# A change to a kernel

A Trainium2 kernel in raw Bass. Each change is traced through the code before it is run; then its result is given, and at the end why.

## The inputs

From the reference program:

~~~python
D_MODEL = 1024
BATCH = 1
SEQ = 1024
DEPTH = 2
GRID_W = 64
CTX_LEN = 256
N_MIXERS = 2
D_RNN = 1024
RG_HEADS = 8
RG_BLOCK = D_RNN // RG_HEADS
RG_CONV = 4
RG_C = 8.0
POOL_WINDOWS = (2, 4, 8, 16)
N_POOL_GROUPS = len(POOL_WINDOWS)
POOL_GROUP = D_MODEL // N_POOL_GROUPS
D_FF = 3 * D_MODEL
FFN_CONV = 3
N_MOD = 6
N_RG_LAYERS = (DEPTH + 1) // 2
N_POOL_LAYERS = DEPTH // 2
EPS = 1e-6
kernel_name = "hybrid_rglru_pool_dit_trunk"
_drawn_inputs = setup_inputs
def setup_inputs(seed: int = 0) -> dict:
    key = jax.random.key(seed)
    ks = iter(jax.random.split(key, 32))
    f32 = jnp.float32
    def nrm(shape, scale):
        return jax.random.normal(next(ks), shape, f32) * scale
    a0 = jax.random.uniform(next(ks), (N_RG_LAYERS, 2, D_RNN), f32, 0.9, 0.999)
    return {
        "x": nrm((BATCH, SEQ, D_MODEL), 1.0),
        "c": nrm((BATCH, D_MODEL), 1.0),
        "ctx": nrm((BATCH, CTX_LEN, D_MODEL), 1.0),
        "c_ctx": nrm((D_MODEL,), 1.0),
        "ada_w": nrm((DEPTH, D_MODEL, N_MOD * D_MODEL), 0.5 * D_MODEL ** -0.5),
        "ada_b": nrm((DEPTH, N_MOD * D_MODEL), 0.01),
        "norm_pre_mix": 1.0 + nrm((DEPTH, D_MODEL), 0.05),
        "norm_post_mix": 1.0 + nrm((DEPTH, D_MODEL), 0.05),
        "norm_pre_ffn": 1.0 + nrm((DEPTH, D_MODEL), 0.05),
        "norm_post_ffn": 1.0 + nrm((DEPTH, D_MODEL), 0.05),
        "rg_w_in": nrm((N_RG_LAYERS, D_MODEL, 2 * D_RNN), D_MODEL ** -0.5),
        "rg_conv_w": nrm((N_RG_LAYERS, RG_CONV, D_RNN), RG_CONV ** -0.5),
        "rg_conv_b": nrm((N_RG_LAYERS, D_RNN), 0.01),
        "rg_gate_a_w": nrm((N_RG_LAYERS, 2, RG_HEADS, RG_BLOCK, RG_BLOCK), RG_BLOCK ** -0.5),
        "rg_gate_a_b": nrm((N_RG_LAYERS, 2, D_RNN), 0.01),
        "rg_gate_x_w": nrm((N_RG_LAYERS, 2, RG_HEADS, RG_BLOCK, RG_BLOCK), RG_BLOCK ** -0.5),
        "rg_gate_x_b": nrm((N_RG_LAYERS, 2, D_RNN), 0.01),
        "rg_lambda": jnp.log(a0) - jnp.log1p(-a0),
        "rg_w_out": nrm((N_RG_LAYERS, D_RNN, D_MODEL), D_RNN ** -0.5),
        "pool_w": nrm((N_POOL_LAYERS, N_POOL_GROUPS, POOL_GROUP, POOL_GROUP), POOL_GROUP ** -0.5),
        "pool_b": nrm((N_POOL_LAYERS, D_MODEL), 0.01),
        "pool_scale": 1.0 + nrm((N_POOL_LAYERS, D_MODEL), 0.1),
        "ffn_w_up": nrm((DEPTH, D_MODEL, 2 * D_FF), D_MODEL ** -0.5),
        "ffn_conv_w": nrm((DEPTH, FFN_CONV, D_FF), FFN_CONV ** -0.5),
        "ffn_conv_b": nrm((DEPTH, D_FF), 0.01),
        "ffn_w_down": nrm((DEPTH, D_FF, D_MODEL), D_FF ** -0.5),
    }
def setup_inputs(seed=0):
    import zlib
    import numpy as np
    out = dict(_drawn_inputs(seed))
    spreads = {}
    factors = {'ctx': 4.244,
     'norm_post_mix': 2.679,
     'norm_post_ffn': 2.917,
     'rg_conv_b': 6.093,
     'rg_gate_a_b': 39.289,
     'rg_gate_x_b': 23.543,
     'pool_b': 8.0,
     'ffn_conv_b': 8.0}
    for name, (base, spread) in spreads.items():
        noise = np.random.default_rng([zlib.crc32(name.encode()), seed]).standard_normal(out[name].shape)
        drawn = base * np.exp(spread * noise) if base else spread * noise
        out[name] = __import__('jax').numpy.asarray(drawn.astype(out[name].dtype))
    for name, factor in factors.items():
        out[name] = (out[name] * factor).astype(out[name].dtype)
    return out
~~~

## The kernel

This version passes the check below. Parts that the changes do not touch are left out, as marked.

~~~python
from contextlib import ExitStack
import concourse.bass as bass
from concourse import mybir
P = 128
D = 1024
T = 1024
NC_ = 256
KT = D // P
HF = 512
NH = 8
FJ = 3 * D // P
GW = 64
# ... lines 13 to 26 left out
BAND_AT = [0]
# ... lines 28 to 33 left out
UP, DN = FJ - 2, FJ - 1
# ... lines 35 to 40 left out
def build_trunk(nc, xT, ctxT, params, ada, wA, wB, wC, gatew, poolw, poolcnt, ident_in, outT):
    with ExitStack() as top:
# ... lines 43 to 46 left out
        def overlay(*plan):
            with ExitStack() as scope:
                out = []
                for n, item in enumerate(plan):
                    if isinstance(item, tuple):
# ... lines 52 to 58 left out
        rawC, S1, rawA = sb("rawC", [P, D]), sb("S1", [P, T]), sb("rawA", [P, D])
# ... lines 60 to 65 left out
        S = [sb("S0", [P, T]), S1]
# ... lines 67 to 93 left out
        T2_hi, T2_lo, T3_hi, T3_lo, T1_hi, T1_lo = overlay(
            64, *((f"T{n}_{part}", [P, KT // 2, HF], F32R) for n in (2, 3, 1) for part in ("hi", "lo")))
# ... lines 96 to 113 left out
        OPS = {"11": (W_hi["A"], W_lo["A"], 0), "12": (W_hi["A"], W_lo["A"], HF),
               "S3": (W_hi["B"], W_lo["B"], 0), "22": (W_hi["B"], W_lo["B"], HF),
               "S1": (So_hi, So_lo, 0), "S2": (So_hi, So_lo, HF), "S4": (So_hi, So_lo, 2 * HF)}
        AGAINST = {"11": (H_hi[:, 0:4, 0:HF], H_lo[:, 0:4, 0:HF]), "12": (H_hi[:, 4:8, 0:HF], H_lo[:, 4:8, 0:HF]),
                   "S4": (H_hi[:, 4:8, HF:T], H_lo[:, 4:8, HF:T]), "22": (T_hi[3], T_lo[3]),
                   "S1": (T_hi[0], T_lo[0]), "S2": (T_hi[1], T_lo[1]), "S3": (T_hi[2], T_lo[2])}
        PE_ORDER = ("11", "12", "S4", "S1", "S2", "S3", "22")
        READY_ORDER = ("11", "12", "S1", "S2", "S4", "S3", "22")
        READY_FIRST = ("S4", "S1", "11", "12", "S2", "S3", "22")
        MADE_ORDER = ("S1", "S2", "S3", "S4")
        ADDED = ("u0", "u2", "u1_part", "u1", "u3", "v1", "v0")
        def step_at(L, j):
            return UP * L + (j - 1)
        def nth(order, name, t):
            return len(order) * t + (order.index(name) + 1 - len(order))
        def done_at(name, t):
            return nth(PE_ORDER, name, t)
        def ready_at(name, t, first=False):
            return nth(READY_FIRST if first else READY_ORDER, name, t)
        def unit_at(s, L, j=0):
            return N_STD + (2 * L + j if s == "A" else L)
        def raw_at(s, L, j=0):
            if isinstance(j, int) and j < 2:
                return N_STD + (FJ * L + j if s == "A" else (FJ - 1) * L)
            return N_STD + (FJ * L + j if s == "A" else (FJ - 1) * L + j - 1)
        def d_count(L, n):
            return n - 8 * (L + 1)
        def made_at(name, t):
            return nth(MADE_ORDER, name, t)
# ... lines 143 to 148 stand in the diff
        pool_w, spare = overlay(128 + FR, ("pool_w", [P, 2, D]), ("spare", [P, 2 * D], F32R))
        cc, cnt_row = overlay(145 + FR, ("cc", [P, 3, len(WINDOWS) * KT]), ("cnt_row", [P, P]))
        cnt3, = overlay(120 + FR, ("cnt3", [P, T]))
        cnt = (raw["C"][:], cnt1[:], Ub[:, 0:T], cnt3[:])
        ps = top.enter_context(nc.psum_tensor("ps", [P, 8, 512], F32))
        AB01, AB23, AB45, AB67 = (ps[:, b:b + 2, :] for b in (0, 2, 4, 6))
        par_full, ctx_full, const_full = sem("par_full"), sem("ctx_full"), sem("const_full")
        x_full = [sem(f"x_full{q}") for q in range(4)]
        x1_full = [sem(f"x1_full{q}") for q in range(4)]
        ada_first_full = [sem(f"ada_first_full{q}") for q in range(5)]
        e_full, e1_full = sem("ada_full"), sem("ada_unit1_full")
        raw_full = {s: sem(f"raw_full_{s}") for s in "ABC"}
        w_hi = {s: sem(f"w_hi_{s}") for s in "ABC"}
        w_ready = {s: sem(f"w_ready_{s}") for s in "ABC"}
        made, op_hi, op_ready, op_done = sem("combined"), sem("op_hi"), sem("op_ready"), sem("op_done")
        t_raw, t_hi, t_lo, t4_lo = sem("t_raw"), sem("t_hi"), sem("t_lo"), sem("t4_lo")
        t1_made, up_added = sem("t1_made"), sem("up_added")
# ... lines 166 to 176 left out
        ada_out, ada_added, coef_ready = sem("ada_out"), sem("ada_added"), sem("coef_ready")
# ... lines 178 to 196 left out
        gelu_done, f_mul, f_hi, f_ready = sem("gelu_done"), sem("f_mul"), sem("f_hi"), sem("f_ready")
# ... lines 198 to 241 left out
        def adds_to(q, h, chain, pairs, tree=0):
            each = {"chain": chain, "tree": pairs + tree, "late": pairs, "acc": 0, "pool": KT - 1}
# ... lines 244 to 269 left out
        def square_cols(q, h, p):
            src, at = square_slot(q, h, p)
            return src[:, at:at + HF]
# ... lines 273 to 291 left out
        def _(sp_):
            def load_raw(s, n):
                if not (isinstance(n, int) and n == 0):
                    sp_.wait_ge(w_ready[s], n)
                if s != "C" and isinstance(n, int) and n >= NH + REPEATED:
                    n -= REPEATED
                sp_.dma_start(raw[s][:], {"A": wA, "B": wB, "C": wC}[s][n]).then_inc(raw_full[s], 16)
            def load_quad(hd):
                if not (isinstance(hd, int) and hd == 0):
# ... lines 301 to 303 left out
            def load_unit(e):
                if isinstance(e, int) and e < 4:
                    sp_.wait_ge(red_made, 4 * NH + (0, 0, 2, 1)[e])
                else:
                    sp_.wait_ge(red_made, 4 * NH + e - 2)
                    if isinstance(e, int) and e == 4:
                        sp_.wait_ge(ada_out, NH + 3)
                dst, full = (E_first, e1_full) if isinstance(e, int) and e in (1, 3) else (E, e_full)
                sp_.dma_start(dst[:], ada[48 + e].rearrange("p (k m) -> p k m", k=KT)).then_inc(full, 16)
            def load_first(g):
                for half in range(2):
                    u = KT * half + 2 * g
                    sp_.dma_start(ada_first[:, g % 3, 2 * half:2 * half + 2], ada[u:u + 2].rearrange("u p c -> p u c"))\
                       .then_inc(ada_first_full[g + half if g == 0 else g + 1], 16)
# ... lines 318 to 385 left out
            def reload_x(L):
                for q in range(2):
                    sp_.wait_ge(x_saved[q], 64 * (L + 1))
                sp_.wait_ge(op_done, done_at("S3", UP * (L + 1)))
# ... lines 390 to 393 left out
            def load_up(L, j):
                n = N_STD - REPEATED + FJ * L + j
                first = isinstance(j, int) and j == 2
                if first:
                    sp_.wait_ge(w_ready["A"], unit_at("A", L, 1) + 1)
                else:
                    sp_.wait_ge(made, made_at("S4", step_at(L, j - 1)))
                    if isinstance(j, int) and j == 3:
                        sp_.wait_ge(op_ready, ready_at("12", step_at(L, 2), True))
# ... lines 403 to 405 left out
                else:
                    sp_.wait_ge(op_ready, ready_at("22", step_at(L, j - 1)))
# ... lines 408 to 411 left out
            def ffn_loads(L, j):
# ... lines 413 to 416 left out
                if not (isinstance(j, int) and j > FJ - 3):
# ... lines 418 to 442 left out
            sp_.wait_ge(ada_out, NH + 1 + FJ)
# ... lines 444 to 461 left out
        def _(pe):
            def product(s, w_cols, pieces, first=True, last=True):
                for w, part in ((W_hi[s], 0), (W_hi[s], 1), (W_lo[s], 0)):
                    for out, hi, lo in pieces:
                        mm = pe.matmul(out, w[:, w_cols:w_cols + P], (hi, lo)[part],
                                       start=first and w is W_hi[s] and part == 0,
# ... lines 468 to 471 left out
            def ada_direct(out):
# ... lines 473 to 477 left out
                mm.then_inc(ada_out, 1)
# ... lines 479 to 483 left out
            def first_pieces(h, order):
                banks = {"A": ps[:, 1:3, :], "B": AB67}
                for s, k in order:
                    if h == 0 and k == 0:
                        pe.wait_ge(w_ready[s], 1)
                    wait_h(pe, 0, h, k)
                    mm = product(s, k * P, [piece(banks[s], H_hi, H_lo, k, h)], k == 0, k == KT - 1)
                    if h and k == KT - 1:
                        mm.then_inc(unit_done[s], 1)
# ... lines 493 to 496 left out
            def ada_columns(n_red, n, out):
# ... lines 498 to 500 left out
                mm.then_inc(ada_out, 1)
            def column_sums(q, h, src, at, first, last):
                for t in range(4):
                    mm = pe.matmul(ps[:, ssq_bank(q, h), 4 * h + t:4 * h + t + 1], src[:, at + t * P:at + t * P + P],
# ... lines 505 to 507 left out
            def square_sums(q, h):
                last, total = square_slot(q, h, KT - 1), square_slot(q, h, 0)
                kind = form(q, h)
                if kind == "chain":
                    end = chain_end(q, h)
                    if q % 2 == 0:
                        for p in range(end, KT):
                            pe.wait_ge(sq_made[h], 8 * q + p + 1)
                            column_sums(q, h, *square_slot(q, h, p), p == end, False)
                    pe.wait_ge(sum_even[h], evens_to(q + 1, h))
                    column_sums(q, h, *total, q == 1 or end == KT, q != 1 or end == KT)
                    if q == 1 and end < KT:
                        pe.wait_ge(sq_made[h], 8 * q + KT)
                        column_sums(q, h, *last, False, True)
                elif kind == "late":
                    for n in range(4):
                        if n < 2:
                            pe.wait_ge((sum_even, sum_odd)[n][h], (evens_to, odds_to)[n](q + 1, h))
                        else:
                            pe.wait_ge(sq_made[h], 8 * q + n + 5)
                        column_sums(q, h, *square_slot(q, h, n if n < 2 else n + 4), n == 0, n == 3)
                elif kind == "pool":
                    pe.wait_ge(sum_odd[h], odds_to(q + 1, h))
                    column_sums(q, h, *total, True, True)
                elif kind == "tree":
                    pe.wait_ge(sum_last[h], trees_to(q + 1, h))
                    column_sums(q, h, *total, True, True)
                else:
                    pe.wait_ge(acc_copied, 1)
                    column_sums(q, h, *total, True, True)
# ... lines 538 to 542 left out
            def spread(q, h):
                pe.wait_ge(rstd_made[h], q + 1)
                for t in range(4):
                    mm = pe.matmul(ps[:, rb_bank(q, h), t * P:t * P + P],
                                   rstd[:, 4 * h + t:4 * h + t + 1].to_broadcast([P, P]), ident[:],
                                   start=True, stop=True)
                mm.then_inc(rb_done[h], 1)
            def norm(q, h):
                square_sums(q, h)
                spread(q, h)
            def ada_rows(g, ks, units=slice(0, 4)):
                n = units.stop - units.start
                out = ps[0:2, 0, units.start * P:units.stop * P].rearrange("v (u m) -> v u m", u=n)
                for k in ks:
                    mm = pe.matmul(out, silu_c[:, k], ada_first[:, g % 3, units, k * P:k * P + P],
                                   start=k == 0, stop=k == KT - 1)
                if units.stop == 4 and KT - 1 in ks:
                    mm.then_inc(rows_done, 1)
            def row_columns(g, copied, made):
                pe.wait_ge(rows_copied, copied)
                if g == 1:
                    pe.wait_ge(first_added, 1)
                for i, u in enumerate(first_units_of(g)):
                    mm = pe.matmul(ps[:, COLS[g], 2 * u:2 * u + 2], ada_row[0:2, i * P:i * P + P], ident[0:2, 0:2],
                                   start=True, stop=True)
                mm.then_inc(made, 1)
            def part_columns(g):
                pe.wait_ge(part_step, 16)
                pe.wait_ge(first_added, 2)
                for i, u in enumerate(first_units_of(g)):
                    for v in range(2):
                        c = 2 * u + v
                        mm = pe.matmul(ps[:, 3, c:c + 1], ada_part[:, v, i], ones[:, 0:1], start=True, stop=True)
                mm.then_inc(ada_cols, 1)
            def pairs(ks):
                return [(s, k) for k in ks for s in "AB"]
            pe.wait_ge(memset_done, 3)
            pe.wait_ge(silu_done, 1)
            for half in range(2):
# ... lines 582 to 617 stand in the diff
            first_pieces(1, [(s, k) for s in "AB" for k in range(5, KT)])
            def head(hd, last=False):
                if not (isinstance(hd, int) and hd == 0):
                    pe.wait_ge(gate_evac, 4 * hd)
                    ada_columns(4 * hd, 4, ps[:, 3, 0:4])
                    pe.wait_ge(g_made, hd)
                    unit("B", hd, AB67)
                pe.wait_ge(gw_full, 16 * hd + 16)
                pe.wait_ge(u_made, hd + 1)
                for gi in range(4):
                    if gi == 0:
                        pe.wait_ge(rec_evac, hd + 1)
                    elif gi == 1:
                        pe.wait_ge(ada_added, hd + 1)
                    else:
# ... lines 633 to 675 left out
            for m in range(KT):
# ... lines 677 to 679 left out
                for k in range(KT):
# ... lines 681 to 685 left out
                    if (m, k) == (1, 3):
                        square_sums(1, 0)
                    if (m, k) == (1, 7):
                        spread(1, 0)
                    if (m, k) == (5, 5):
                        square_sums(2, 0)
                    if (m, k) == (6, 1):
                        spread(2, 0)
                    mm = product(s, k * P, [(ps[:, m % 4], H_hi[:, k, hs(1)], H_lo[:, k, hs(1)])],
                                 k == 0, k == KT - 1)
                mm.then_inc(unit_done[s], 1)
            def down(L, j):
                c = FJ * L + j
                first = isinstance(j, int) and j == 0
                pe.wait_ge(w_ready["C"], DN * L + j + 1)
                pe.wait_ge(f_ready, DN * L + j + 1)
                for m in range(KT):
                    if first:
                        if m == 2:
                            pe.wait_ge(u_evac, 2 * L + 2)
                            if L == 0:
# ... lines 707 to 715 stand in the diff
                    else:
                        pe.wait_ge(d_added, d_count(L, 8 * c + m - 2))
                    b = (0, 4, 2)[m % 3] if first else (4, 0, 6)[m % 3]
                    product("C", m * P, [(ps[:, b + h], F_hi[:, hs(h)], F_lo[:, hs(h)]) for h in range(2)])\
                        .then_inc(d_done, 1)
            def down_last(L):
                c = FJ * (L + 1) - 1
                q = 3 + 4 * L
                bank = (6, 7, 0, 1, 4, 5)
                def half_tile(n, last):
                    h, m = divmod(n, KT)
                    s, hi, lo = ("A", W_hi["B"], W_lo["B"]) if last else ("C", F_hi, F_lo_last)
                    return product(s, m * P, [(ps[:, bank[n % 6]], hi[:, hs(h)], lo[:, hs(h)])], not last, last)
                pe.wait_ge(w_ready["C"], DN * (L + 1))
                pe.wait_ge(f_ready, DN * (L + 1))
                pe.wait_ge(d_added, d_count(L, 8 * (c - 1)))
                pe.wait_ge(up_added, added_at("v1", UP * (L + 1)))
                for n in range(6):
                    if n == 2 and L == 0:
                        pe.wait_ge(ada_added, NH + FJ)
# ... lines 736 to 740 left out
                for n in range(6, 2 * KT):
# ... lines 742 to 748 left out
                    if n == 9:
                        square_sums(q, 0)
                    if n == 11:
                        spread(q, 0)
                square_sums(q, 1)
                if L == 0:
                    add_squares(4, 0, (0, 1))
                spread(q, 1)
            def quarter(name, t, first=False):
                hi, lo, at = OPS[name]
                right = AGAINST[name]
                pe.wait_ge(op_ready, ready_at(name, t, first))
                for k in range(KT // 2):
                    if first and name == "22":
                        pe.wait_ge(t4_lo, 4 * (t // UP) + k + 1)
# ... lines 764 to 770 stand in the diff
            def ffn_step(L, j):
                t, c = step_at(L, j), FJ * L + j
                static = isinstance(j, int)
                first, last = static and j == 2, static and j == FJ - 1
                if not (first and L == 0):
                    pe.wait_ge(up_added, added_at("v0", t - 1))
                if first:
                    pe.wait_ge(d_copied, 8 * L + 6)
                quarter("11", t, first)
# ... lines 780 to 786 stand in the diff
                    pe.wait_ge(ada_added, NH + j)
# ... lines 788 to 798 stand in the diff
            def first_pair(L, h):
                a, b, c = ("A", AB01), ("B", AB45), ("C", AB23)
                joint = 6 if h else 0 if L == 0 else KT
                order = [(u, k) for k in range(joint) for u in (a, b)]
                order += [(u, k) for u in (a, b) for k in range(joint, KT)]
                order += [(c, k) for k in range(KT)]
                for (s, banks), k in order:
                    if k == 0 and s == "C":
                        pe.wait_ge(extra_ready, L + 2)
                        if L == 0:
                            pe.wait_ge(y_evac, 2 * KT)
                    elif k == 0:
                        pe.wait_ge(w_ready[s], unit_at(s, L) + 1)
                    wait_h(pe, 2 + 2 * L, h, k)
                    if (L, h, s) == (0, 0, "A"):
                        if k == 0:
                            pe.wait_ge(y_evac, KT + 5)
                        if k == 3:
                            square_sums(1, 1)
                        if k == 7:
                            spread(1, 1)
                    if (L, h, s, k) == (1, 0, "A", 4):
                        square_sums(5, 1)
                    if (L, h, s, k) == (1, 0, "A", 7):
                        spread(5, 1)
# ... lines 824 to 826 left out
            def ffn(L):
# ... lines 828 to 836 left out
                if L == 0:
                    pe.wait_ge(ada_added, NH + 2)
# ... lines 839 to 853 left out
            def z_tile(i, hook=False):
# ... lines 855 to 859 left out
                for g in range(4):
                    if hook and g == 2:
                        spread(4, 1)
# ... lines 863 to 870 left out
            def window_sums(n):
# ... lines 872 to 890 left out
                for i in tiles:
# ... lines 892 to 894 left out
                    for z in (ZT_hi, ZT_lo):
                        split = z is ZT_hi and r0 < covered < r1
                        for a0, a1 in ((r0, covered), (covered, r1)) if split else ((r0, r1),):
                            at = BAND_AT[g] + (a0 - (2 * i - w // 2 + 1)) * GW
                            mm = pe.matmul(out[:, (a0 - 8 * h) * GW:(a1 - 8 * h) * GW], z[:, i, mt * P:mt * P + P],
                                           band[:, at:at + (a1 - a0) * GW], start=i == tiles[0] and z is ZT_hi,
# ... lines 901 to 910 left out
            square_sums(4, 1)
# ... lines 912 to 914 left out
            for n in range(2 * KT):
                window_sums(n)
                if n == 9:
                    square_sums(5, 0)
                if n == 10:
                    spread(5, 0)
            square_sums(6, 0)
            spread(6, 0)
            ffn(1)
        @block.scalar
        def _(act):
            A = act.activation
            def round_hi(s, n):
                act.wait_ge(raw_full[s], 16 * n + 16)
                if not (isinstance(n, int) and n == 0):
                    act.wait_ge(unit_done[s], n)
                A(W_hi[s][:], raw[s][:], ACT.Copy).then_inc(w_hi[s], 1)
            def round_down(L, j):
                n = DN * L + j
                act.wait_ge(raw_full["C"], 16 * n + 16)
                if not (isinstance(n, int) and n == 0):
                    act.wait_ge(d_done, 8 * (FJ * L + j))
                A(W_hi["C"][:], raw["C"][:], ACT.Copy).then_inc(w_hi["C"], 1)
            def round_op(name, L, j):
                t = step_at(L, j)
                dst, _, at = OPS[name]
                if name in ("S1", "S2", "S4"):
                    act.wait_ge(made, made_at(name, t))
                    src, src_at = So_raw, at
                else:
                    s = "A" if name[0] == "1" else "B"
                    src, src_at = raw[s], at
                    act.wait_ge(raw_full[s], 16 * raw_at(s, L, j) + 16)
                    if name == "S3":
                        act.wait_ge(made, made_at("S3", t))
                    if isinstance(j, int) and j == 2:
# ... lines 951 to 953 left out
                A(dst[:, at:at + HF], src[:, src_at:src_at + HF], ACT.Copy).then_inc(op_hi, 1)
            def square(q, h, p, src, scale=1.0, bias=0.0):
# ... lines 956 to 958 left out
                elif q in (4, 6):
# ... lines 960 to 963 left out
                elif q == 0:
                    if h == 1 and p == 0:
                        act.wait_ge(ssq_done[0], 1)
                elif p < 2:
                    act.wait_ge(ssq_done[1], q)
                elif p >= 4:
# ... lines 970 to 975 left out
            def fill_h(i, L, ffn_part, h, ks=range(KT)):
                for k in ks:
                    act.wait_ge(x_scaled, 16 * i + 8 * h + k + 1)
                    c = 48 * L + 24 * ffn_part + k
                    if k % 2 == 0:
                        A(H_hi[:, k, hs(h)], Y[:, k, hs(h)], ACT.Identity, bias=M[:, c:c + 1]).then_inc(h_hi, 1)
                    else:
                        A(Y[:, k, hs(h)], Y[:, k, hs(h)], ACT.Identity, bias=M[:, c:c + 1]).then_inc(affine_made, 1)
                        act.wait_ge(affine_made, AFFINE_BASE[i] + 4 * h + k // 2 + 1)
                        A(H_hi[:, k, hs(h)], Y[:, k, hs(h)], ACT.Copy).then_inc(h_hi, 1)
# ... lines 986 to 988 left out
            act.wait_ge(softplus_step, 1)
            A(sp[:, 1], sp[:, 0], ACT.Exp, scale=-1.0).then_inc(softplus_step, 1)
            act.wait_ge(softplus_step, 3)
            A(sp[:, 3], sp[:, 2], ACT.Ln).then_inc(softplus_step, 1)
            def copy_rows(n):
                act.wait_ge(rows_done, n)
                A(ada_row[0:2, :], ps[0:2, 0, :], ACT.Copy).then_inc(rows_copied, 1)
            def context_pair(g):
                wait_coef(act, g)
                for k in (2 * g, 2 * g + 1):
                    A(ctx_x[:, k], ctx_x[:, k], ACT.Identity, scale=cAc[:, k:k + 1], bias=Mc[:, k:k + 1])\
                        .then_inc(caffine, 1)
                act.wait_ge(caffine, 2 * g + 2)
                A(Hc_hi[:, 2 * g:2 * g + 2], ctx_x[:, 2 * g:2 * g + 2], ACT.Copy).then_inc(chi, 1)
# ... lines 1003 to 1011 stand in the diff
            round_hi("B", 0)
            fill_h(0, 0, 0, 0, (0, 1))
            act.wait_ge(ctx_full, 16)
            A(ctx_sq[:], ctx_x[:], ACT.Square).then_inc(csq_made, 1)
            copy_rows(2)
            fill_h(0, 0, 0, 0, (2, 3))
            act.wait_ge(ctx_norm_step, 1)
            A(rms_c[:], ps[:, 5, 0:2], ACT.Sqrt, scale=1.0 / D, bias=eps[:, 0:1]).then_inc(ctx_norm_step, 1)
# ... lines 1020 to 1031 stand in the diff
            fill_h(0, 0, 0, 1)
            def gated_hi(h, k):
                act.wait_ge(gy_made, k + 1)
                A(H_hi[:, k, hs(h)], Y[:, k, hs(h)], ACT.Copy).then_inc(h_hi, 1)
            def head(hd, last=False):
                first = isinstance(hd, int) and hd == 0
                act.wait_ge(unit_done["A"], hd + 1)
                if not first:
                    act.wait_ge(u_made, hd)
                A(rec[:, 2:2 + NC_], ps[:, 0, 0:NC_], ACT.Copy)
                A(rec[:, 2 + LAT:2 + TA], flat(ps[:, 1:3, :]), ACT.Copy).then_inc(rec_evac, 1)
                act.wait_ge(rec_evac, hd + 1)
                if not first:
                    act.wait_ge(gate_done, 4 * hd)
                    act.wait_ge(iu_made, 2 * hd)
# ... lines 1047 to 1128 left out
            def fill_ffn(L, h, ks=range(KT)):
                act.wait_ge(coef_ready, 2 + 2 * L)
                fill_h(1 + 2 * L, L, 1, h, ks)
# ... lines 1132 to 1171 left out
            def copy_p1(t):
                act.wait_ge(op_done, done_at("11", t))
                if isinstance(t, int) and t % UP == 1:
                    act.wait_ge(t4_lo, 4 * (t // UP) + 4)
                if not (isinstance(t, int) and t == 1):
                    act.wait_ge(up_added, added_at("u2", t - 1))
                A(t1[:], ps[:, OUT["11"]], ACT.Copy).then_inc(t1_made, 1)
            def copy_u(L, j, banks):
# ... lines 1180 to 1187 left out
                if j:
                    act.wait_ge(f_mul, DN * L + j)
                tap(L, j)
            def round_f(L, j):
                act.wait_ge(f_mul, DN * L + j + 1)
                A(F_hi[:], S[1][:], ACT.Copy).then_inc(f_hi, 1)
            def ffn_first(L):
# ... lines 1195 to 1203 left out
                if L == 0:
                    act.wait_ge(ada_out, NH + 3)
                for name in ("S4", "S1"):
# ... lines 1207 to 1216 left out
                round_op("S2", L, 2)
# ... lines 1218 to 1222 left out
                for name in ("S3", "22"):
# ... lines 1224 to 1227 left out
            def ffn_step(L, j):
                t = step_at(L, j)
                static = isinstance(j, int)
# ... lines 1231 to 1234 left out
                if not last:
                    round_op("11", L, j + 1)
                    round_op("12", L, j + 1)
                    if not first:
                        round_op("S1", L, j + 1)
# ... lines 1240 to 1243 left out
                act.wait_ge(up_added, added_at("u1", t))
                act.wait_ge(f_mul, DN * L + j)
                tap(L, j)
                if first:
                    round_op("S1", L, j + 1)
                if not last:
                    round_op("S2", L, j + 1)
                    round_op("S4", L, j + 1)
                    round_op("S3", L, j + 1)
# ... lines 1253 to 1326 left out
        def _(pool):
# ... lines 1328 to 1348 left out
            def ada_product(e):
                if isinstance(e, int) and e == 1:
                    pool.wait_ge(e1_full, 16)
                    dst = E_first
                else:
                    pool.wait_ge(e_full, 16 if isinstance(e, int) and e == 0 else 16 * (e - 1))
# ... lines 1355 to 1364 left out
            def combine(name, L, j):
                t = step_at(L, j)
                A1, A2, B1, B2 = (raw[s][:, hs(h)] for s in "AB" for h in range(2))
                S1_, S2_, S4_ = (So_raw[:, i * HF:i * HF + HF] for i in range(3))
                dst, a, b, op, before = {
                    "S1": (S1_, B1, B2, ALU.add, None), "S2": (S2_, S1_, A1, ALU.subtract, "S1"),
                    "S3": (B1, A1, B1, ALU.subtract, "S1"), "S4": (S4_, A2, S2_, ALU.subtract, "S2")}[name]
# ... lines 1372 to 1376 left out
                if name != "S3" and not (isinstance(t, int) and t == 1):
# ... lines 1378 to 1467 left out
            def lo_of_op(name, L, j):
                t = step_at(L, j)
                hi, lo, at = OPS[name]
                if name in ("S1", "S2", "S4"):
                    src = So_raw[:, at:at + HF]
                    if name != "S4":
                        pool.wait_ge(made, made_at("S2" if name == "S1" else "S4", t))
                else:
                    src = raw["A" if name[0] == "1" else "B"][:, at:at + HF]
                pool.wait_ge(op_hi, ready_at(name, t, isinstance(j, int) and j == 2))
                TT(lo[:, at:at + HF], src, hi[:, at:at + HF].bitcast(F32), ALU.subtract).then_inc(op_ready, 1)
            def ffn_first(L):
                lo_of_unit("A", unit_at("A", L, 1))
                combine("S1", L, 2)
                combine("S2", L, 2)
                f_remainder(L, 0)
                lo_of_unit("C", DN * L)
                combine("S3", L, 2)
                combine("S4", L, 2)
# ... lines 1487 to 1494 left out
            def f_remainder(L, j, dst=F_lo):
                pool.wait_ge(f_hi, DN * L + j + 1)
                TT(dst[:], S[1][:], F_hi[:].bitcast(F32), ALU.subtract).then_inc(f_ready, 1)
            def ffn_step(L, j):
                static = isinstance(j, int)
# ... lines 1500 to 1503 left out
                lo_of_unit("C", DN * L + (j - 1))
# ... lines 1505 to 1531 left out
            pool.wait_ge(ada_out, NH + 1 + FJ)
# ... lines 1533 to 1558 left out
            def count_diagonal(n):
# ... lines 1560 to 1565 left out
                at = (i0 - 4 * h) * P
                TT(cnt_diag(n)[:, at:at + m * P].rearrange("p (i c) -> p i c", c=P),
# ... lines 1568 to 1587 left out
        def _(dve):
# ... lines 1589 to 1617 left out
            def norm_scale(q, h):
                c = slice(4 * h, 4 * h + 4)
                dve.wait_ge(rms_made[h], q + 1)
                if q:
                    dve.wait_ge(rb_done[h], q)
                dve.reciprocal(rstd[:, c], rms[:, c]).then_inc(rstd_made[h], 1)
            def ada_sum(p, i):
                dve.wait_ge(ada_out, NH + 1 + p)
                start = isinstance(p, int) and p == 0
# ... lines 1627 to 1630 left out
            def ada_quad(hd):
# ... lines 1632 to 1634 left out
                for k in range(KT):
# ... lines 1636 to 1642 left out
                    else:
                        dve.wait_ge(ada_out, hd + 1)
                        STT(red[:], rows, s_k, total, ALU.mult, ALU.add).then_inc(red_made, 4)
            def add_ada_bias(out, first, n, count):
                dve.wait_ge(ada_out, count)
                TT(M[:, bass.ds(first, n)], out, col("ada_b", first, n), ALU.add).then_inc(ada_added, 1)
# ... lines 1649 to 1704 left out
            def first_coefs(g):
                if g < 3:
                    dve.wait_ge(ada_cols, g + 1)
                else:
                    dve.wait_ge(ada_out, 1)
# ... lines 1710 to 1716 left out
                at = slice(KT + 2 * g, KT + 2 * g + 2)
                norm = col("npre_mix", 2 * g, 2)
                scaled = STT(cA[:, 0, 2 * g:2 * g + 2], M[:, at], 1.0, norm, ALU.add, ALU.mult)
                if g == 3:
                    scaled.then_inc(ada_added, 1)
                STT(cAc[:, 2 * g:2 * g + 2], Mc[:, at], 1.0, norm, ALU.add, ALU.mult)\
                    .then_inc(first_coef if g < 3 else coef_ready, 1)
                wait_coef(dve, g)
            def ada_parts(ks):
                dve.wait_ge(ada_first_full[3], 32)
                for k in ks:
                    for v in range(2):
                        step = 2 * k + v
                        rows, s_k = ada_first[:, 2, :, k * P:k * P + P], silu_c[:, k, v:v + 1]
                        total = ps[:, (2, 7)[v]].rearrange("p (u m) -> p u m", u=4)
                        if step > 1:
                            dve.wait_ge(part_step, step - 1)
                        if k == 0:
                            TS(total, rows, s_k, None, ALU.mult).then_inc(part_step, 1)
                        else:
                            STT(total if k < KT - 1 else ada_part[:, v], rows, s_k, total,
                                ALU.mult, ALU.add).then_inc(part_step, 1)
            dve.wait_ge(silu_done, 1)
            for p in range(1, KT):
                dve.wait_ge(sq_made[0], p + 1)
                if p > 1:
# ... lines 1743 to 1755 stand in the diff
            dve.wait_ge(ctx_norm_step, 4)
            TT(ctx_x[:], ctx_x[:], ps[:, 5, NC_:2 * NC_].unsqueeze(1).to_broadcast([P, KT, NC_]), ALU.mult)\
# ... lines 1758 to 1765 stand in the diff
                for tap in range(1, 4):
                    dve.wait_ge(conv_step, 3 * hd + tap)
                    STT(u[:], rec[:, tap:tap + TA], col("rg_conv_w", tap * NH + hd), u[:], ALU.mult, ALU.add)\
                        .then_inc(conv_step if tap < 3 else u_made, 1)
            def scans(hd, d, iu=iu_made):
                n = 2 * hd + d + 1
                dve.wait_ge(sqrt_made, n)
                STT(TH[d][:], RA[d][:], 1.0, TH[d][:], ALU.add, ALU.mult).then_inc(mult_made, 1)
                dve.wait_ge(mult_made, n)
                dve.wait_ge(iu, n if iu is iu_made else 1)
                TT(IB[d][:], IB[d][:], TH[d][:], ALU.mult).then_inc(b_made, 1)
                dve.wait_ge(b_made, n)
                rev = slice(None, None, -1 if d else 1)
                a, b, h = ([t[:, 0:NC_][:, rev], t[:, LAT:TA][:, rev]] for t in (RA[d], IB[d], TH[d]))
# ... lines 1780 to 1793 left out
            def head(hd, last=False):
# ... lines 1795 to 1800 left out
                if last:
                    dve.wait_ge(ada_added, NH)
# ... lines 1803 to 1823 left out
            dve.wait_ge(ada_added, NH + 1)
            gates(1, 0, 1).then_inc(coef_ready, 1)
            norm_scale(1, 0)
# ... lines 1827 to 1831 left out
            norm_scale(2, 0)
# ... lines 1833 to 1838 left out
            norm_scale(1, 1)
# ... lines 1840 to 1843 left out
            norm_scale(2, 1)
# ... lines 1845 to 1850 left out
            def later_coefs():
                add_ada_bias(ps[:, 3, 0:2], 46 + 2 * FJ, 2, NH + 1 + FJ)
                dve.wait_ge(ada_added, NH + 1 + FJ)
# ... lines 1854 to 1867 left out
            def add_down_last(L):
                i, q = 1 + 2 * L, 3 + 4 * L
                for n in range(2 * KT):
# ... lines 1871 to 1886 left out
                    if n == 11:
                        norm_scale(q, 0)
                gate_tiles(i, q, 0, range(4))
                norm_scale(q, 1)
                gate_tiles(i, q, 0, range(4, KT))
                if L == 0:
                    gate_tiles(i, q, 1, range(6))
                    norm_scale(4, 0)
            def right_raws(L):
# ... lines 1896 to 1911 left out
                gated(L, 0)
# ... lines 1913 to 1929 left out
            def right_lo(L, n, ks=range(KT // 2)):
                for k in ks:
                    dve.wait_ge(t_hi, 16 * L + (0, 8, 4, 12)[n] + k + 1)
                    TT(T_lo[n][:, k], T_raw[n][k], T_hi[n][:, k].bitcast(F32), ALU.subtract)\
                        .then_inc(t_lo, 1)
# ... lines 1935 to 1947 left out
            def gated(L, j):
                dve.wait_ge(gelu_done, FJ * L + j + 1)
                if isinstance(j, int) and j < 2:
                    if j:
                        dve.wait_ge(unit_done["A"], unit_at("A", L, 1) + 1)
                        dve.wait_ge(d_done, 8 * (FJ * L + j))
                    else:
                        dve.wait_ge(unit_done["B"], unit_at("B", L) + 1)
                    TT(S[1][:], S[0][:], flat(AB67 if j else AB45), ALU.mult).then_inc(f_mul, 1)
                else:
                    dve.wait_ge(d_done, 8 * (FJ * L + j))
                    dve.wait_ge(up_added, added_at("v0", step_at(L, j)))
                    TT(S[1][:], S[0][:], V[:], ALU.mult).then_inc(f_mul, 1)
            def ffn_first(L):
                if L == 0:
                    dve.wait_ge(cols_made, 1)
                    dve.wait_ge(ada_out, NH + 2)
                    dve.reciprocal(cc[:, 1], ps[:, 6, 8:8 + 4 * KT]).then_inc(cols_step, 1)
                    add_ada_bias(ps[:, 6, 0:2], 48, 2, NH + 2)
                right_raws(L)
                if L == 0:
# ... lines 1969 to 1986 stand in the diff
                if L == 0 and not first:
                    ada_sum(j - 1, 1)
                if not first:
                    gated(L, j - 1)
                dve.wait_ge(op_done, done_at("12", t))
                dve.wait_ge(t1_made, t)
                TT(u_0, t1[:], p["12"], ALU.add).then_inc(up_added, 1)
                if L == 0:
                    if not first:
                        add_ada_bias(ps[:, 0, 0:2], 46 + 2 * j, 2, NH + 1 + j)
                    ada_sum(j, 0)
                dve.wait_ge(op_done, done_at("S2", t))
                TT(U2[:], t1[:], p["S2"], ALU.add).then_inc(up_added, 1)
                dve.wait_ge(up_added, added_at("u2", t))
                dve.wait_ge(op_done, done_at("S1", t))
                TT(u_1, U2[:], p["S1"], ALU.add).then_inc(up_added, 1)
                dve.wait_ge(up_added, added_at("u1_part", t))
                dve.wait_ge(op_done, done_at("S4", t))
                TT(u_1, u_1, p["S4"], ALU.add).then_inc(up_added, 1)
                dve.wait_ge(op_done, done_at("S3", t))
                TT(U2[:], U2[:], p["S3"], ALU.add).then_inc(up_added, 1)
                dve.wait_ge(up_added, added_at("u3", t))
                TT(V[:, hs(1)], U2[:], p["S1"], ALU.add).then_inc(up_added, 1)
                conv_left(L, j)
                dve.wait_ge(op_done, done_at("22", t))
                TT(V[:, hs(0)], U2[:], p["22"], ALU.subtract).then_inc(up_added, 1)
# ... lines 2013 to 2017 left out
                dve.wait_ge(up_added, added_at("v0", t))
                dve.wait_ge(f_ready, DN * (L + 1))
# ... lines 2020 to 2042 left out
            norm_scale(4, 1)
# ... lines 2044 to 2046 left out
            for n in range(2 * KT):
# ... lines 2048 to 2057 left out
                if n == 10:
                    norm_scale(5, 0)
# ... lines 2060 to 2073 left out
            norm_scale(6, 0)
            last_sum(5, 1)
            scale_tiles(3, 6, 0, X, ks=range(7))
            norm_scale(5, 1)
# ... lines 2078 to 2081 left out
            norm_scale(6, 1)
# ... lines 2083 to 2125 left out
~~~

## The check

Each version is built for the chip and then run in the instruction-level simulator with its race detector on. The run must end, and the outputs must be finite and agree with the reference within bounds. A version can fail by a data race, a semaphore race, a deadlock, NaN or inf, wrong values, a read of memory that it has not written, or a refusal by the build. The simulator fills memory that was never written with NaN and refuses most reads of bytes that still belong to an earlier tile. The race detector takes semaphore waits and drains, with what follows from them, as order. Queue order serves between TensorE's matmuls and transposes, except in the row-tile case below; on another engine it does not order a compute instruction's write after an earlier compute instruction's read, whatever the distance. It also counts as data races, when nothing orders them, two engines on one PSUM bank and 32-partition quadrant, reads included; two matmuls from different row tiles of one tiling mode into one bank and quadrant; and two Pool instructions in which different Q7 cores both read or both write the same 16 partitions, the cores being counted from each operand's start partition. A wait on an engine's compute instruction covers its earlier compute instructions. Most reads of SBUF or PSUM bytes last written under another tensor's name are refused, padding included.

## Change 1, to the kernel above

~~~diff
--- before.py
+++ after.py
@@ -143,6 +143,7 @@
         def added_at(name, t):
             return nth(ADDED, name, t)
         OUT = {"11": 2, "12": 3, "S4": 6, "S1": 7, "S2": 2, "S3": 3, "22": 2}
+        OUT_FIRST = {"11": 2, "12": 3, "S4": 0, "S1": 1, "S2": 4, "S3": 5, "22": 6}
         ZT_hi, ZT_lo = overlay(("ZT_hi", [P, KT, T], F32R), ("ZT_lo", [P, KT, T], F32R))
         band, cnt1, edge = overlay(96, ("band", [P, BAND_AT[-1]], F32R), ("cnt1", [P, T]),
                                    ("edge", [P, len(WINDOWS), 2, GW]))
@@ -582,36 +583,34 @@
                 pe.wait_ge(ada_first_full[half], 16)
                 ada_rows(0, range(KT), slice(2 * half, 2 * half + 2))
             pe.wait_ge(const_full, 16)
+            square_sums(0, 0)
             row_columns(0, 1, ada_cols)
-            square_sums(0, 0)
-            pe.wait_ge(ada_first_full[2], 32)
-            ada_rows(1, range(3))
             spread(0, 0)
-            ada_rows(1, range(3, KT))
-            first_pieces(0, pairs((0,)))
+            pe.wait_ge(ada_first_full[2], 16)
+            ada_rows(1, range(KT))
+            first_pieces(0, pairs((0, 1)))
             row_columns(1, 2, ada_cols)
-            first_pieces(0, pairs((1,)))
             pe.wait_ge(csq_made, 4)
             for t in range(2):
                 mm = pe.matmul(ps[:, 5, t:t + 1], ctx_sq[:, 0, t * P:t * P + P], ones[:, 0:1],
                                start=True, stop=True)
             mm.then_inc(ctx_norm_step, 1)
-            pe.wait_ge(ada_first_full[4], 32)
-            ada_rows(3, range(4))
+            pe.wait_ge(ada_first_full[4], 16)
+            ada_rows(3, range(5))
+            first_pieces(0, pairs((2, 3)))
             pe.wait_ge(ctx_norm_step, 3)
             for t in range(2):
                 mm = pe.matmul(ps[:, 5, NC_ + t * P:NC_ + t * P + P], rstd_c[:, t:t + 1].to_broadcast([P, P]), ident[:],
                                start=True, stop=True)
             mm.then_inc(ctx_norm_step, 1)
-            first_pieces(0, pairs((2, 3)))
-            ada_rows(3, range(4, KT))
             part_columns(2)
-            row_columns(3, 3, ada_out)
-            first_pieces(0, pairs((4, 5)))
+            ada_rows(3, range(5, KT))
             pe.wait_ge(ctx_norm_step, 5)
             square_sums(0, 1)
-            first_pieces(0, pairs((6, 7)))
+            row_columns(3, 3, ada_out)
+            first_pieces(0, pairs((4,)))
             spread(0, 1)
+            first_pieces(0, pairs((5, 6, 7)))
             pe.wait_ge(ada_added, 1)
             first_context(ps[:, 0, 0:NC_])
             first_pieces(1, pairs(range(5)))
@@ -707,9 +706,13 @@
                                 pe.wait_ge(ada_added, NH + 3)
                         if m > 2:
                             pe.wait_ge(d_copied, 8 * L + m - 2)
+                    elif isinstance(j, int) and j == 1 and m < 3:
+                        pe.wait_ge(up_added, added_at(("u3", "v1", "v0")[m], step_at(L, 2)))
+                        if m == 0 and L == 0:
+                            pe.wait_ge(ada_added, NH + 2 + j)
                     elif m < 2:
                         pe.wait_ge(d_added, d_count(L, 8 * c))
-                        if m == (not (isinstance(j, int) and j == 1)) and L == 0:
+                        if m == 1 and L == 0:
                             pe.wait_ge(ada_added, NH + 2 + j)
                     elif m == 2:
                         pe.wait_ge(up_added, added_at("v1", step_at(L, j + 1)))
@@ -764,7 +767,8 @@
                     elif first and name in MADE_ORDER[:3]:
                         pe.wait_ge(t_lo, 12 * (t // UP) + 4 * MADE_ORDER.index(name) + k + 1)
                     for w, part in ((hi, 0), (hi, 1), (lo, 0)):
-                        mm = pe.matmul(ps[:, OUT[name]], w[:, at + k * P:at + k * P + P], right[part][:, k],
+                        mm = pe.matmul(ps[:, (OUT_FIRST if first else OUT)[name]], w[:, at + k * P:at + k * P + P],
+                                       right[part][:, k],
                                        start=k == 0 and w is hi and part == 0,
                                        stop=k == KT // 2 - 1 and w is lo)
                 mm.then_inc(op_done, 1)
@@ -780,7 +784,6 @@
                 quarter("12", t, first)
                 if first:
                     pe.wait_ge(d_copied, 8 * (L + 1))
-                    pe.wait_ge(f_mul, DN * L + 2)
                 else:
                     pe.wait_ge(d_added, d_count(L, 8 * (c - 1)))
                 if L == 0 and not first:
@@ -788,11 +791,16 @@
                     ada_columns(4 * NH + 2 * j - 2, 2, ps[:, 0, 0:2])
                 quarter("S4", t, first)
                 quarter("S1", t, first)
-                pe.wait_ge(t1_made, t)
+                if not first:
+                    pe.wait_ge(t1_made, t)
                 quarter("S2", t, first)
-                pe.wait_ge(up_added, added_at("u0", t))
+                if not first:
+                    pe.wait_ge(up_added, added_at("u0", t))
                 quarter("S3", t, first)
-                pe.wait_ge(up_added, added_at("u2", t))
+                if first:
+                    pe.wait_ge(f_mul, DN * L + 2)
+                else:
+                    pe.wait_ge(up_added, added_at("u2", t))
                 quarter("22", t, first)
                 if not last:
                     down(L, j - 1)
@@ -1003,9 +1011,8 @@
             for m in range(KT):
                 act.wait_ge(x_full[m // 2], 16)
                 square(0, 0, m, Y[:, m, hs(0)])
-                if m == 5:
-                    copy_rows(1)
             act.preload_act_table(ACT.Sqrt)
+            copy_rows(1)
             act.wait_ge(memset_done, 3)
             norm_root(0, 0)
             round_hi("A", 0)
@@ -1020,12 +1027,13 @@
             for m in range(KT):
                 act.wait_ge(x1_full[m // 2], 16)
                 square(0, 1, m, Y[:, m, hs(1)])
-            copy_rows(3)
             act.wait_ge(ctx_norm_step, 5)
             context_pair(0)
             context_pair(1)
-            fill_h(0, 0, 0, 0, (4, 5))
+            copy_rows(3)
+            fill_h(0, 0, 0, 0, (4,))
             norm_root(0, 1)
+            fill_h(0, 0, 0, 0, (5,))
             context_pair(2)
             fill_h(0, 0, 0, 0, (6, 7))
             context_pair(3)
@@ -1743,13 +1751,12 @@
                     dve.wait_ge(sum_odd[0], p - 1)
                 to = square_cols(0, 0, 0)
                 TT(to, to, square_cols(0, 0, p), ALU.add).then_inc(sum_odd[0], 1)
+            norm_scale(0, 0)
             first_coefs(0)
-            norm_scale(0, 0)
             scale_tiles(0, 0, 0, Y, ks=(0, 1))
-            ada_parts(range(2))
+            ada_parts(range(5))
             first_coefs(1)
             scale_tiles(0, 0, 0, Y, ks=(2, 3))
-            ada_parts(range(2, 5))
             dve.wait_ge(ctx_norm_step, 2)
             dve.reciprocal(rstd_c[:], rms_c[:]).then_inc(ctx_norm_step, 1)
             ada_parts(range(5, KT))
@@ -1758,8 +1765,8 @@
                 .then_inc(ctx_norm_step, 1)
             first_coefs(2)
             scale_tiles(0, 0, 0, Y, ks=(4, 5))
+            norm_scale(0, 1)
             first_coefs(3)
-            norm_scale(0, 1)
             scale_tiles(0, 0, 0, Y, ks=(6, 7))
             scale_tiles(0, 0, 1, Y)
             def convolve(hd):
@@ -1969,18 +1976,14 @@
                     add_ada_bias(ps[:, 3, 0:2], 50, 2, NH + 3)
                 right_lo(L, 0)
                 taps(L, 1)
-                right_lo(L, 1, (0, 1))
-                if L:
-                    gated(L, 1)
-                right_lo(L, 1, (2, 3))
+                right_lo(L, 1)
+                gated(L, 1)
                 right_lo(L, 2)
-                if L == 0:
-                    gated(L, 1)
             def ffn_step(L, j):
                 t = step_at(L, j)
                 static = isinstance(j, int)
                 first, last = static and j == 2, static and j == FJ - 1
-                p = {name: ps[:, OUT[name]] for name in OPS}
+                p = {name: ps[:, (OUT_FIRST if first else OUT)[name]] for name in OPS}
                 u_0, u_1 = Ub[:, 1:HF + 1], Ub[:, HF + 1:T + 1]
                 if not first:
                     conv_right(L, j - 1)
~~~

### Trace

1. Hunks in order.
- `OUT_FIRST` is added: S4→0, S1→1, S2→4, S3→5, 22→6.
- PE prologue: row matmuls, `first_pieces`, `spread` and `row_columns` are reordered. The waits on `ada_first_full[2]` and `ada_first_full[4]` go from 32 to 16.
- `down`: for j == 1 and m < 3 the waits become u3, v1, v0 of the first step. The `ada_added` wait moves to m == 0.
- `quarter` and the DVE table `p` use `OUT_FIRST` when `first`.
- PE `ffn_step`: the `f_mul` wait moves to just before "22". The `t1_made`, u0 and u2 waits become conditional on `not first`.
- ScalarE: `copy_rows(1)` and `copy_rows(3)` move later and `norm_root(0, 1)` comes after tile 4.
- DVE: `norm_scale` goes ahead of `first_coefs`, `ada_parts` is regrouped as 0..4 then 5..7, and `gated(L, 1)` comes before `right_lo(L, 2)`.

2. `OUT_FIRST`: could a first-step quarter overwrite a bank still being read? `down(L, 0)` uses b in (0, 4, 2), so banks 0..5. S4, S1, S2 and S3 write 0, 1, 4, 5, all after `pe.wait_ge(d_copied, 8 * (L + 1))`, that is all eight output tiles copied. "22" writes bank 6, which `gated(L, 1)` reads as part of AB67; `pe.wait_ge(f_mul, DN * L + 2)` now stands directly before "22". Closed.

3. Removed waits for the first step: S2 no longer lands in bank 2 (product "11") but in 4, so `t1_made` is not needed there. S3 leaves bank 3 for 5, so u0 is not needed. "22" leaves bank 2, so u2 is not needed. DVE reads `p[...]` from the same table with the same `first`. Closed.

4. `down(L, 1)` takes b = 4, 0, 6. At m = 0, banks 4 and 5 hold S2 and S3; the wait is u3, the add that reads S3, and S2's read (u2) is earlier on DVE. At m = 1, banks 0 and 1 hold S4 and S1; v1 is the last reader of S1 and u1 is ahead of it. At m = 2, bank 6 holds "22", read by v0. Each wait covers its readers.

5. `gated(L, 1)` moved up: does it wait on something that waits on it? It needs `d_done` 8 * (FJ * L + 1), from `down(L, 0)`, before the first step's quarters on the PE. The PE waits for `f_mul` only before "22", and S3 needs `t_lo` from `right_lo(L, 2)`, which DVE issues after `gated`. `gated` waits on the PE's `down(L, 0)`, which precedes S3. No cycle shows.

6. Prologue order against deadlock. ScalarE's `copy_rows(1)` waits `rows_done` 1, which the PE increments before `square_sums(0, 0)`; its squares are issued earlier, so the PE can finish. `spread(0, 0)` needs DVE `norm_scale(0, 0)`, which no longer stands behind `first_coefs(0)`. `pairs((0, 1))` needs tiles 0 and 1, scaled after `first_coefs(0)` and rounded before `copy_rows(2)`. `pairs((2, 3))` follows `row_columns(1, ...)`, which feeds `first_coefs(1)`. `copy_rows(3)` follows `context_pair(1)`, while the PE gets `ada_rows(3, range(5, KT))` out after `part_columns(2)`, which needs `part_step` 16, done before DVE waits `ctx_norm_step` 4. The printed chain advances; helper lines left out are not guessed at.

7. Changed counts: `pe.wait_ge(ada_first_full[2], 16)`. Who increments it? `load_first(g)` issues two DMAs, `for half in range(2)`, with `.then_inc(ada_first_full[g + half if g == 0 else g + 1], 16)`. For g = 0: half 0 → semaphore 0, half 1 → semaphore 1, each reaching 16, and the PE waits per half with a slice. For g = 1: both halves → semaphore 2, total 32. For g = 2: both → semaphore 3, and DVE keeps `dve.wait_ge(ada_first_full[3], 32)`. For g = 3: both → semaphore 4, total 32. `load_first` is not in the diff.

8. What does the PE read behind 16? `ada_rows(1, range(KT))` uses the default `units=slice(0, 4)`, so each matmul reads `ada_first[:, 1, 0:4, ...]`. Half 0 wrote units 0:2 and half 1 writes units 2:4. The same holds for `ada_rows(3, range(5))` on slot 3 % 3 = 0, which held g = 0 before. So at least half the bytes need the second DMA.

9. Does another wait cover the second DMA? Between the g = 0 waits and `ada_rows(1, ...)` the PE waits on `const_full`, on square and row-copy counts, and on `rstd_made` in `spread(0, 0)`. None of the printed ones follows from the second g = 1 load; `ada_cols` and `part_step` concern other slots or come later. `ada_first_full[3]` is waited on by DVE for g = 2, in `ada_parts`, which stands after the `norm_scale(0, 0)` that `spread(0, 0)` needs. Nothing printed closes it.

10. Does 16 name a definite event? Both DMAs are issued back to back in `load_first` with no wait between them and share the semaphore. The Trainium skill on DMA states that completion is not FIFO per issuing engine, and that two in-flight DMAs sharing one semaphore let a partial count be filled by the later one's early engines. So 16 can be met by half 0, by half 1, or by a mixture, and the other half's increment is unordered with this wait. At 32, both had to land. The wait itself is therefore ambiguous, and the read after it is unordered with the second write.

11. Weighing: the FFN bank moves and the reordered prologue close. The faulty places are the two lowered waits. Ambiguity at the wait on `ada_first_full[2]` exists on every schedule and is met before the matmuls it guards. An unordered read of units 2:4 is the consequence and the near alternative, with stale or unwritten bytes only if the PE really arrives early. The forecast is a semaphore race at that first wait.

Verdict before the run: it fails with a semaphore race (chance of passing: 4 in 100).

### Result

The version failed with a semaphore race.

~~~text
SemaphoreRace: PE (I-484) waits for semaphore $113 ada_first_full2 >= 16, which can be met by SP (I-60) (incremented it to 16) and also by SP (I-61) (incremented it to 32): on hardware the wait may pass after either.
~~~

## Trying a fix

Steps 7 to 10 found this fault: PE (I-484) waits for `ada_first_full2 >= 16`, while SP (I-60) and SP (I-61), the two halves of `load_first(1)`, raise it to 16 and 32. The wait must name 32. The wait on `ada_first_full[4]`, fed by both halves of `load_first(3)`, has the same slip.

~~~diff
--- before.py
+++ after.py
@@ -587,5 +587,5 @@
             row_columns(0, 1, ada_cols)
             spread(0, 0)
-            pe.wait_ge(ada_first_full[2], 16)
+            pe.wait_ge(ada_first_full[2], 32)
             ada_rows(1, range(KT))
             first_pieces(0, pairs((0, 1)))
@@ -596,5 +596,5 @@
                                start=True, stop=True)
             mm.then_inc(ctx_norm_step, 1)
-            pe.wait_ge(ada_first_full[4], 16)
+            pe.wait_ge(ada_first_full[4], 32)
             ada_rows(3, range(5))
             first_pieces(0, pairs((2, 3)))
~~~

At 32 each wait needs both halves of its load, so no single increment can meet it early and the reads of units 0:4 follow both writes. The count 32 is the total each semaphore reaches in the kernel before the change, so no new deadlock follows from it. The remaining risk is a second fault in the reordered prologue or in the moved banks of the first step, where some helper lines are left out; the trace's steps 2 to 6 found none. Chance of passing: 85 in 100.

The patched version passed the check.

The run confirms both waits at 32 together; neither hunk was run alone, and the patched version was not run on a chip. The patch cures the fault and adds no more order than the reads of `units=slice(0, 4)` need. It gives up only the two lowered counts, with any start of `ada_rows(1, ...)` or `ada_rows(3, ...)` before both halves have landed. The bank moves and the reordered prologue stay, and the printed code shows no other place to mend.

## Why change 1 failed

The message reports that the wait for 16 on `ada_first_full[2]` can be met by either of two DMAs. An increment that a wait does not count is safe when it is ordered after the wait or after the increments that the wait counted; the second half's increment is ordered after neither. The message names only this wait; that the wait on `ada_first_full[4]` is open in the same way is read from the code. Before the change, a wait for 32 on each of the two semaphores protected these reads: 32 is reached only when both DMAs of a group have completed.

A chip would be exposed too. By the Trainium skill's DMA page, as step 10 uses it, a count of 16 does not prove that either half has landed. Whether a chip run reads stale weights depends on timing.

The trace in hindsight. The forecast was right. Steps 7, 8 and 10 decided it.

Two descriptions of the diff are off, without bearing on the forecast. Step 1 says the `ada_added` wait moves to m == 0, but for j == 1 the old test `m == (not (isinstance(j, int) and j == 1))` already put it at m == 0. Step 5 says `gated(L, 1)` moved up, which holds for L = 0 only: for L = 1 it moved down, behind the second half of `right_lo(L, 1)`. Step 6 leaned on helper lines left out and said so. Step 9's search for a covering wait was limited to printed lines; the message shows the wait itself was ambiguous.

The patched version keeps the bank moves, the reordered prologue and the moved `gated(L, 1)`, so the doubts closed in steps 2 to 6 are settled for the simulator.

To carry over. When a change lowers a wait on a DMA semaphore, count every DMA that increments it and the bytes read behind the wait: with two loads in flight on one semaphore, only the sum of both increments shows that both landed.
